# A change to a kernel

A Trainium2 kernel in raw Bass. Each change is traced through the code before it is run; then its result is given, and at the end why.

## The inputs

From the reference program:

~~~python
D_MODEL = 1024
BATCH = 1
SEQ = 512
DEPTH = 1
DEC_BATCH = 1
DEC_SEQ = 1024
PAST_LEN = 128
RMS_EPS = 1e-6
ATT_HEADS = 4
ATT_QK_DIM = 64
ATT_V_DIM = 2 * ATT_QK_DIM
ATT_WIDTH = ATT_HEADS * ATT_V_DIM
ROPE_DIM = ATT_QK_DIM // 4
ROPE_THETA = 500000.0
Q_BLOCK = 128
SSM_HEADS = 8
SSM_HEAD_DIM = 64
SSM_WIDTH = SSM_HEADS * SSM_HEAD_DIM
SSM_GROUPS = 2
SSM_STATE = 128
CONV_WIDTH = 5
CHUNK = 128
DT_MIN = 0.001
DT_MAX = 0.1
MIX_WIDTH = ATT_WIDTH + SSM_WIDTH
Q_COLS = ATT_HEADS * 2 * ATT_QK_DIM
K_COLS = ATT_HEADS * 2 * ATT_QK_DIM
V_COLS = ATT_WIDTH
Z_COLS = SSM_WIDTH
XBC_COLS = SSM_WIDTH + 2 * SSM_GROUPS * SSM_STATE
DT_COLS = 2 * SSM_HEADS
IN_COLS = Q_COLS + K_COLS + V_COLS + Z_COLS + XBC_COLS + DT_COLS
IN_SPLITS = (Q_COLS, Q_COLS + K_COLS, Q_COLS + K_COLS + V_COLS,
             Q_COLS + K_COLS + V_COLS + Z_COLS,
             Q_COLS + K_COLS + V_COLS + Z_COLS + XBC_COLS)
N_EXPERTS = 16
EXPERT_FF = 1024
CAPACITY_FACTOR = 2
~~~

The reference program's inputs, by name, type and shape:

~~~text
x_prompt: float32 [1, 512, 1024]
x_sample: float32 [1, 1024, 1024]
norm1_g: float32 [1, 1024]
w_in: float32 [1, 1024, 3088]
lam_qk: float32 [1, 4, 64]
attn_sub_g: float32 [1, 128]
conv_w: float32 [1, 5, 1024]
conv_b: float32 [1, 1024]
dt_bias: float32 [1, 2, 8]
a_log: float32 [1, 2, 8]
d_skip: float32 [1, 8]
ssm_norm_g: float32 [1, 512]
w_out: float32 [1, 1024, 1024]
norm2_g: float32 [1, 1024]
w_router: float32 [1, 1024, 16]
w_gate: float32 [1, 16, 1024, 1024]
w_up: float32 [1, 16, 1024, 1024]
w_down: float32 [1, 16, 1024, 1024]
final_g: float32 [1024]
~~~

## The kernel

This version passes the check below. Parts that the changes do not touch are left out, as marked.

~~~python
from contextlib import ExitStack
import concourse.bass as bass
from concourse import mybir
ALU = mybir.AluOpType
ACT = mybir.ActivationFunctionType
AX = mybir.AxisListType
F32 = mybir.dt.float32
F32R = mybir.dt.float32r
BF16 = mybir.dt.bfloat16
U32 = mybir.dt.uint32
P = 128
D = 1024
KT = D // P
CW = 256
BLK = 512
TPB = BLK // P
EPS = 1e-6
# ... lines 18 to 20 left out
NE = 16
# ... lines 22 to 25 left out
NT = 12
# ... lines 27 to 29 left out
ECH = 12
# ... lines 31 to 34 left out
for _name, _w in (("conv_w", 40), ("conv_b", 8), ("d_skip", 4), ("ssm_g", 4), ("sub_g", 1), ("dt_bias", 16),
                  ("a_log", 16), ("lam", 256), ("router", KT * NE)):
# ... lines 37 to 41 left out
class Order:
    def __init__(self, engine, sem):
        self.engine, self.sem, self.n = engine, sem, 0
    def step(self, ins):
        self.n += 1
        ins.then_inc(self.sem, 1)
    def wait(self):
        self.engine.wait_ge(self.sem, self.n)
    def link(self, ins):
        self.step(ins)
        self.wait()
def hybrid_encoder(nc, x, w_in, w_out, w_moe, params, consts, rope, gains, y):
# ... lines 54 to 56 left out
    def at(name, kb, shape, dt=F32):
        return nc.alloc_sbuf_tensor_at(name, shape, dt, offset=base + int(kb * KB) // 32 * 32)
    def sem(name):
        return ctx.enter_context(nc.semaphore(name))
    with ctx:
# ... lines 62 to 71 left out
        S0 = 160.25
        conv_acc = [at("conv_acc0", S0, [P, 1024]), at("conv_acc1", 124, [P, 1024])]
        cos_t = at("cos_t", S0 + 4, [P, BLK])
        sin_t = at("sin_t", S0 + 6, [P, BLK])
        stage = at("stage", S0 + 8, [P, 2, BLK])
        tmp = at("tmp", S0 + 12, [P, 2, BLK])
        xin = at("xin", S0 + 16, [P, 2, D])
# ... lines 79 to 82 left out
        wgtT = at("wgtT", S0 + 16, [P, 2, 1024])
        oatt = at("oatt", S0, [P, 8, 512])
        xf = at("xf", 48, [P, 8, 2, 512])
        state = [at("state_f", 96, [P, 8, 512]), at("state_b", 112, [P, 8, 512])]
        xs = at("xs", S0, [P, 2, 2, 512])
        btok = at("btok", S0 + 8, [P, 2, 256])
        scan_t = [at("scan_f", S0 + 10, [P, 512]), at("scan_b", 188.5, [P, 512])]
        er, cr = [[at(f"{name}{s}", 16 + 16 * i + 8 * (1 - FIRST_OUT_CHUNK[s] % 2), [P, 4, 512]) for s in range(2)]
                  for i, name in enumerate(("er", "cr"))]
        dr = at("dr", S0, [P, 3, 512])
        lr = at("lr", S0 + 6, [P, 3, 512])
        mr = at("mr", S0 + 12, [P, 4, 512])
        zin = at("zin", S0 + 20, [P, 2, 512])
        sq = at("sq", S0, [P, 8, BLK])
        mix_hi = at("mix_hi", 48, [P, KT, 1024], F32R)
        mix_lo = at("mix_lo", 96, [P, KT, 1024], F32R)
        x2 = at("x2", 128, [P, 8, D])
        h2 = at("h2", S0, [P, 4, D])
        h2T = at("h2T", 84, [P, 2, KT, P])
        gain2 = at("gain2", 92, [P, D])
        aff = at("aff", 80, [P, P])
        aff2 = at("aff2", 80.5, [P, P])
        lgT = at("lgT", 124, [NE, 1024])
        affT = at("affT", 120, [NE, 1024])
        xe_s = at("xe_s", 48, [P, D])
        xe_p = at("xe_p", 52, [P, D])
# ... lines 109 to 114 left out
        ye_s = at("ye_s", 88, [P, D])
        ye_p = at("ye_p", 92, [64, D])
# ... lines 117 to 119 left out
        wraw_x = at("wraw_x", S0, [P, 2, KT * CW])
        old = (MOE_CHUNK % 2, 1 - MOE_CHUNK % 2)
        moe_raw = [wraw[:, old[0], :], wraw[:, old[1], :], wraw_x[:, 0, :], wraw_x[:, 1, :]]
        moe_hi = [whi[:, old[0]], whi[:, old[1]], whi_x[:, 0], whi_x[:, 1]]
        moe_lo = [wlo[:, old[0]], wlo[:, old[1]], wlo_x[:, 0], wlo_x[:, 1]]
# ... lines 125 to 132 stand in the diff
        cst = at("cst", 190.5, [P, NCST])
        par = at("par", 194, [P, NPAR])
        o = 194 + NPAR * 4 / KB + 0.1
        small = at("small", o, [P, 8, NT])
# ... lines 137 to 143 left out
        topv = at("topv", o + 0.9, [NE, TOK])
        topi = at("topi", o + 1.65, [NE, TOK], U32)
        topf = at("topf", o + 2.4, [NE, TOK])
        o += 0.75
        gate_s = at("gate_s", o + 2.4, [P, NE])
        gate_p = at("gate_p", o + 2.5, [64, NE])
        idx_s = at("idx_s", o + 2.6, [P, NE], U32)
        idx_p = at("idx_p", o + 2.7, [64, NE], U32)
        gcur_s = at("gcur_s", o + 2.8, [P, 1])
        gcur_p = at("gcur_p", o + 2.85, [64, 1])
        gi_s = at("gi_s", o + 2.9, [P, 1], U32)
        gi_p = at("gi_p", o + 2.95, [64, 1], U32)
# ... lines 156 to 163 stand in the diff
        psum = ctx.enter_context(nc.psum_tensor("psum", [P, 8 * 512], F32))
        pb = [psum[:, i * 512:(i + 1) * 512] for i in range(8)]
        z_dram = nc.dram_tensor("z_scratch", (3, P, 4, BLK), F32).ap()
        h2_dram = nc.dram_tensor("h2_scratch", (NT * P, D), F32).ap()
        acc_dram = nc.dram_tensor("acc_scratch", (NT * P, D), F32).ap()
# ... lines 169 to 171 left out
        def p_(name, i=None, n=None):
            a, b = PAR[name]
            return par[:, a:b] if i is None else par[:, a + i:a + i + (n or 1)]
# ... lines 175 to 220 left out
        xs_in, xp_in = sem("xs_in"), sem("xp_in")
        xturn, xhi_done, xlo_done = sem("xturn"), sem("xhi_done"), sem("xlo_done")
        tile_done, red_done, silu_done, hm_done = sem("tile_done"), sem("red_done"), sem("silu_done"), sem("hm_done")
# ... lines 224 to 232 stand in the diff
        block = ctx.enter_context(nc.Block())
        def block_tile(b):
            return {0: 0, 1: TPB, 2: 0}[b]
# ... lines 236 to 250 left out
        def turned(kk):
            return pb[6 + kk % 2].rearrange("p (k n) -> p k n", k=2)[:, :, 0:TOK]
        def used(j):
# ... lines 254 to 265 stand in the diff
        def chunk_split(eng, e, j):
            eng.wait_ge(w_lo_done, e * ECH + MOE_CHUNK + j + 1)
        Q_PIECES = ((0, 0), (0, 1), (1, 1), (1, 0))
# ... lines 269 to 272 left out
        def phase(eng, n, but=None):
            for s in (phase_act, phase_dve, phase_pool):
                if s is not but:
                    eng.wait_ge(s, n)
        @block.sync
        def _(sp):
            sp.dma_start(cst[:, :], consts).then_inc(cst_in, 16)
            sp.dma_start(par[:, :], params).then_inc(par_in, 16)
            def load(g, src):
                if g >= 2:
                    sp.wait_ge(w_lo_done, g - 1)
                sp.dma_start(wraw[:, g % 2, :], src).then_inc(raw_in[g % 2], 16)
            sp.wait_ge(xin_in[1], 16)
# ... lines 286 to 293 left out
            phase(sp, 13)
            for i in (2, 3):
                sp.dma_start(moe_raw[i], w_moe[i]).then_inc(moe_raw_in[i][0], 16)
            def load_moe(e, j):
                sp.wait_ge(w_lo_done, e * ECH + (MOE_CHUNK + j + 1))
                i = ECH * ((j + 4) // ECH) + moe_src[(j + 4) % ECH]
# ... lines 300 to 338 stand in the diff
            own = Order(pool, own_pool)
            def load_tile(t):
                if t >= 2:
# ... lines 342 to 345 left out
            pool.dma_start(gain[:, :], gains[0]).then_inc(gain_in, 16)
            for s, (t0, nt, blocks, cap) in enumerate(SEQS):
                ph = 7 * s
                L = nt * P
# ... lines 350 to 380 left out
                def k_lo(h, halves):
                    for c_ in halves:
                        pool.wait_ge(khi_done, 2 * (HEADS * s + h) + c_ + 1)
                        rows, other = slice(64 * c_, 64 * c_ + 64), slice(64 * (1 - c_), 64 * (1 - c_) + 64)
                        pool.tensor_tensor(khl[other, h % 2, c_, 0:L], kT[rows, h, 0:L],
                                           khl[rows, h % 2, c_, 0:L].bitcast(F32), ALU.subtract
                                           ).then_inc(klo_done, 1)
                def q_lo(a, pieces):
                    h, i = (4 * a) // nt, (4 * a) % nt
                    for c_, half in pieces:
                        pool.wait_ge(qhi_done, 4 * (t0 + a) + Q_PIECES.index((c_, half)) + 1)
                        rows = slice(64 * c_, 64 * c_ + 64)
                        pool.tensor_tensor(qhl[64 * half:64 * half + 64, a % 2, 2 + c_, :],
                                           qT[rows, h, i * P:i * P + BLK],
                                           qhl[rows, a % 2, c_, :].bitcast(F32), ALU.subtract).then_inc(qlo_done, 1)
# ... lines 396 to 404 left out
                for cc in range(nt):
# ... lines 406 to 409 left out
                    for d in range(2):
                        ins = pool.tensor_tensor(
# ... lines 412 to 418 left out
                for cc in range(nt):
# ... lines 420 to 426 left out
                    if 1 <= ch - 1 <= nt - 2:
# ... lines 428 to 432 left out
                        pool.tensor_tensor(state[1][:, ch - 2, :], state[1][:, ch - 2, :], scan_t[1][:, :],
                                           ALU.add).then_inc(scan_b_done, 1)
# ... lines 435 to 447 left out
                for k in range(6):
                    pool.wait_ge(mix_hi_done, KT * s + k + 1)
                    src = qT[:, k, 0:L] if k < 4 else xbc[:, k - 4, 2:2 + L]
                    pool.tensor_tensor(mix_lo[:, k, 0:L], src, mix_hi[:, k, 0:L].bitcast(F32), ALU.subtract)
# ... lines 452 to 461 left out
                for j in range(nt):
# ... lines 463 to 466 left out
                    pool.dma_start(acc_dram[t * P:(t + 1) * P, :], x2[:, j, :]).then_inc(x2_out[t % 4], 16)
# ... lines 468 to 477 left out
            def gather(e1, first=False):
# ... lines 479 to 481 left out
                pool.tensor_tensor(pmark[:, 0:1], pmark[:, 1:2], pmark[:, 2:3], ALU.add).then_inc(adds_done, 1)
                pool.indirect_dma_start(out=xe_s[:, :], out_offset=None, in_=h2_dram,
                                        in_offset=bass.IndirectOffsetOnAxis(ap=gi_s[:, 0:1], axis=0)
                                        ).then_inc(xs_in, 16)
                pool.indirect_dma_start(out=xe_p[0:64, :], out_offset=None, in_=h2_dram,
                                        in_offset=bass.IndirectOffsetOnAxis(ap=gi_p[:, 0:1], axis=0)
                                        ).then_inc(xp_in, 16)
            def expert(e):
                pool.wait_ge(xturn, (e + 1) * 4)
                gather(e + 1)
                pool.wait_ge(cur_ready, e + 1)
# ... lines 493 to 501 stand in the diff
                                        ).then_inc(sc_s, 16)
                pool.indirect_dma_start(out=acc_dram, in_=ye_p[:, :], in_offset=None, compute_op=ALU.add,
                                        out_offset=bass.IndirectOffsetOnAxis(ap=si_p[:, 0:1], axis=0)
                                        ).then_inc(sc_p, 16)
                pool.wait_ge(sc_s, e * 16 + 16)
                pool.wait_ge(sc_p, e * 16 + 16)
                pool.wait_ge(scattered, e + 1)
                pool.tensor_tensor(pmark[:, 3:4], pmark[:, 1:2], pmark[:, 2:3], ALU.add).then_inc(scattered, 1)
            pool.memset(pmark[:, :], 0.0).then_inc(own_pool, 1)
            pool.memset(pmark2[:, :], 0.0).then_inc(scattered, 1)
            own.n += 1
# ... lines 513 to 539 stand in the diff
                                    ).then_inc(end_out, 16)
            pool.wait_ge(end_done, 2)
            pool.indirect_dma_start(out=y, in_=xe_s[:, :], in_offset=None, out_offset=rows_at(gi_s)
# ... lines 543 to 545 left out
        def _(act):
# ... lines 547 to 553 left out
            def rms(t):
                act.wait_ge(xin_in[t % 2], 16 * (t // 2 + 1))
                act.activation(junk[:, :], xin[:, t % 2, :], ACT.Square, accum_out=small[:, 0, t:t + 1]
                               ).then_inc(ss_done, 1)
                act.wait_ge(ms_done, t + 1)
                act.activation(small[:, 2, t:t + 1], small[:, 1, t:t + 1], ACT.Sqrt).then_inc(rms_done, 1)
# ... lines 560 to 589 left out
            for s, (t0, nt, blocks, cap) in enumerate(SEQS):
                ph = 7 * s
                L = nt * P
                if s:
                    phase(act, ph, phase_act)
                for b in blocks:
# ... lines 596 to 603 left out
                    for m in range(NM):
# ... lines 605 to 611 left out
                        src = pb[m % 4][:, :]
                        tok = block_tile(b) * P
                        if m < 8:
                            ins = act.activation(xbc[:, m, 2 + tok:2 + tok + BLK], src, ACT.Copy)
                        elif m < 20 or m == 24:
# ... lines 617 to 619 left out
                            ins = act.activation(stage[:, r % 2, :], src, ACT.Copy, scale=0.125 if m < 12 else 1.0)
                        else:
# ... lines 622 to 624 left out
                            ins = act.activation(tmp[:, m % 2, :], src, ACT.Silu)
# ... lines 626 to 683 left out
                use_table(ACT.Sqrt)
                squares(act, s, nt - 1)
                act.wait_ge(osum_done, s + 1)
                act.activation(asum[:, 2, 0:4 * nt], asum[:, 1, 0:4 * nt], ACT.Sqrt).then_inc(orms_done, 1)
# ... lines 688 to 723 left out
                for n4 in range(4 * nt):
# ... lines 725 to 731 left out
                    for hh in range(4):
                        col = (nt - 1 - cc) * 16 + 8 * d + 4 * g + hh
                        ins = act.activation(lr[:, n % 3, hh * P:(hh + 1) * P], dr[:, n % 3, hh * P:(hh + 1) * P],
                                             ACT.Exp, bias=dts[:, 7, col:col + 1])
# ... lines 736 to 744 left out
                use_table(ACT.Sqrt)
# ... lines 746 to 748 left out
                act.activation(dts[:, 1, 0:2 * nt], dts[:, 0, 0:2 * nt], ACT.Sqrt).then_inc(nrms_done, 1)
# ... lines 750 to 759 left out
                for i in range(nt + 4):
                    if i < nt:
# ... lines 762 to 764 left out
                        act.activation(junk[:, :], x2[:, i, :], ACT.Square, accum_out=small[:, 0, i:i + 1]
                                       ).then_inc(ss2_done, 1)
                    if 1 <= i <= nt:
                        act.wait_ge(ms2_done, t0 + i)
                        act.activation(small[:, 2, i - 1:i], small[:, 1, i - 1:i], ACT.Sqrt).then_inc(rms2_done, 1)
# ... lines 770 to 790 left out
            def turned_out(n, pairs):
                for kk in pairs:
                    act.wait_ge(xturn, n * 4 + kk + 1)
# ... lines 794 to 804 stand in the diff
                    act.wait_ge((end_s, end_p)[i], half + 1)
                    src, out = ((xe_s[:, cols], small[:, 4, 2 + half:3 + half]),
                                (xe_p[0:64, cols], small[0:64, 4, 4 + half:5 + half]))[i]
                if squared(n) > 1:
                    act.wait_ge(fss, squared(n) - 1)
                act.activation(junk[0:src.shape[0], 0:src.shape[1]], src, ACT.Square, accum_out=out).then_inc(fss, 1)
            def roots(n, src, out):
# ... lines 812 to 833 stand in the diff
                    if not (last and j >= ECH - 2):
                        i = j + 2
                        landed, before = moe_raw_in[i % 4]
                        act.wait_ge(landed, e * (16 * ECH // 4) + 16 * (before + i // 4 + 1))
                        act.wait_ge(tile_done, e * TILES + 2 + (used(j - 2) if j >= 2 else 0))
                        act.activation(moe_hi[i % 4], moe_raw[i % 4].rearrange("p (k n) -> p k n", k=KT), ACT.Copy
# ... lines 840 to 853 left out
                        final_stage(e, j)
                    if j in (9, 11) and last:
                        half = (j - 9) // 2
# ... lines 857 to 870 stand in the diff
                        act.wait_ge(tile_done, e * TILES + 2 + used(j))
                        if half == 0:
                            act.wait_ge(cur_ready, e + 1)
                        act.activation(tp[:, half, :], bank_p[64:P, :], ACT.Copy).then_inc(tp_done, 1)
                        act.activation(ye_s[:, half * BLK:(half + 1) * BLK], bank_s, ACT.Copy,
                                       scale=gcur_s[:, 0:1]).then_inc(ys_done, 1)
                    if j == 9 and not last:
# ... lines 878 to 886 stand in the diff
            own = Order(dve, own_dve)
            tt, ts, stt = dve.tensor_tensor, dve.tensor_scalar, dve.scalar_tensor_tensor
# ... lines 889 to 894 left out
            def normed(t):
                dve.wait_ge(ss_done, t + 1)
                ts(small[:, 1, t:t + 1], small[:, 0, t:t + 1], 1.0 / D, EPS, ALU.mult, ALU.add).then_inc(ms_done, 1)
                dve.wait_ge(rms_done, t + 1)
                own.link(dve.reciprocal(small[:, 3, t:t + 1], small[:, 2, t:t + 1]))
                stt(out=xin[:, t % 2, :], in0=xin[:, t % 2, :], scalar=small[:, 3, t:t + 1], in1=gain[:, :],
# ... lines 901 to 913 left out
            def chosen(s):
                cols = slice(128 * s, 128 * s + SEQS[s][3])
                own.link(dve.tensor_copy(topf[:, cols], topi[:, cols]))
                own.link(ts(topf[:, cols], topf[:, cols], float(SEQS[s][0] * P), None, ALU.add))
# ... lines 918 to 922 left out
            own.link(dve.tensor_reduce(lamt[:, 0:2], conv_acc[0][:, 0:128].rearrange("p (i j) -> p i j", i=2), AX.X,
                                       ALU.add))
            own.link(ts(lamt[:, 8:9], p_("sub_g"), 1.0 - LAM_INIT, None, ALU.mult))
            dve.wait_ge(own_act, 3)
            own.link(tt(lamt[:, 4:5], lamt[:, 2:3], lamt[:, 3:4], ALU.subtract))
            own.link(ts(lamt[:, 6:7], lamt[:, 4:5], LAM_INIT, -1.0, ALU.add, ALU.mult))
            own.link(ts(stat[:, 1, :], stat[:, 0, :], -1.0, None, ALU.mult))
# ... lines 930 to 933 left out
            for s, (t0, nt, blocks, cap) in enumerate(SEQS):
                ph = 7 * s
                L = nt * P
                if s:
                    phase(dve, ph, phase_dve)
                own.step(dve.memset(xbc[:, :, 0:2], 0.0))
                own.link(dve.memset(xbc[:, :, 2 + L:4 + L], 0.0))
                for b in blocks:
# ... lines 942 to 949 left out
                    def second_step(m):
# ... lines 951 to 953 left out
                        if m < 16:
# ... lines 955 to 960 left out
                            own.step(tt(tmp[:, 0, :], st, cos_t[:, :], ALU.mult))
# ... lines 962 to 964 left out
                            tt(dst, tmp[:, 0, :], tmp[:, 1, :], ALU.add).then_inc(rot_out, 1)
                        elif m < 20:
# ... lines 967 to 976 left out
                    for m in range(NM):
# ... lines 978 to 984 left out
                        if b == blocks[-1] and 2 <= m < 10:
# ... lines 986 to 990 left out
                            own.link(ts(acc[:, 0:L], xbc[:, i, 0:L], p_("conv_w", 5 * i), None, ALU.mult))
                            for w in range(1, 5):
                                ins = stt(out=acc[:, 0:L], in0=xbc[:, i, w:w + L], scalar=p_("conv_w", 5 * i + w),
                                          in1=acc[:, 0:L], op0=ALU.mult, op1=ALU.add)
# ... lines 995 to 1011 left out
                def dt_step(i):
                    if i == 0:
                        own.link(tt(grid(5), grid(6), rep(p_("dt_bias")), ALU.add))
                        own.link(ts(dts[:, 1, sl], dts[:, 5, sl], -1.0, None, ALU.mult))
                        tt(dts[:, 1, sl], dts[:, 5, sl], dts[:, 1, sl], ALU.min).then_inc(dt_v, 1)
                    elif i == 1:
                        dve.wait_ge(dt_a, 3 * s + 1)
                        ts(dts[:, 3, sl], dts[:, 2, sl], 1.0, None, ALU.add).then_inc(dt_v, 1)
                    else:
                        dve.wait_ge(dt_v, 4 * s + 2)
                        own.step(ts(dts[:, 8, sl], dts[:, 3, sl], -1.0, None, ALU.add))
                        own.link(dve.reciprocal(dts[:, 9, sl], dts[:, 3, sl]))
# ... lines 1024 to 1026 left out
                        own.link(tt(dts[:, 8, sl], dts[:, 8, sl], dts[:, 4, sl], ALU.add))
                        own.link(ts(dts[:, 5, sl], dts[:, 5, sl], 0.0, None, ALU.max))
                        own.link(tt(dts[:, 5, sl], dts[:, 5, sl], dts[:, 8, sl], ALU.add))
                        tt(grid(6), grid(5), rep(stat[:, 1, :]), ALU.mult).then_inc(dt_v, 1)
                def weights(w):
# ... lines 1032 to 1034 left out
                    own.link(dve.reciprocal(rsum[:, 2 * (w % 8):2 * (w % 8) + 2], ostat[:, 1, o2:o2 + 2]))
                    own.link(stt(out=ostat[:, 2, o2:o2 + 1], in0=ostat[:, 1, o2:o2 + 1],
                                 scalar=rsum[:, 2 * (w % 8) + 1:2 * (w % 8) + 2], in1=lamt[:, 6:7],
                                 op0=ALU.mult, op1=ALU.mult))
                    stt(out=sl[:, 0, 0:L], in0=sl[:, 1, 0:L], scalar=ostat[:, 2, o2:o2 + 1], in1=sl[:, 0, 0:L],
                        op0=ALU.mult, op1=ALU.add).then_inc(wg_done, 1)
# ... lines 1041 to 1046 left out
                def summed(a):
                    h, i = (4 * a) // nt, (4 * a) % nt
                    dve.wait_ge(o_squared, t0 + a + 1)
                    dve.tensor_reduce(asum[:, 0, 0:4 * nt].rearrange("p (t h) -> p t h", h=4)[:, i:i + 4, h],
                                      osq[:, :].rearrange("p (t n) -> p t n", t=4), AX.X, ALU.add
                                      ).then_inc(o_summed, 1)
                for c_ in range(2):
                    dve.wait_ge(khi_done, 2 * HEADS * s + c_ + 1)
                    rows, other = slice(64 * c_, 64 * c_ + 64), slice(64 * (1 - c_), 64 * (1 - c_) + 64)
                    tt(khl[other, 0, c_, 0:L], kT[rows, 0, 0:L], khl[rows, 0, c_, 0:L].bitcast(F32), ALU.subtract
# ... lines 1057 to 1076 left out
                ts(asum[:, 1, 0:4 * nt], asum[:, 0, 0:4 * nt], 1.0 / P, EPS, ALU.mult, ALU.add).then_inc(osum_done, 1)
                dve.wait_ge(orms_done, s + 1)
                own.link(dve.reciprocal(asum[:, 3, 0:4 * nt], asum[:, 2, 0:4 * nt]))
# ... lines 1080 to 1088 left out
                own.step(ts(grid(7)[:, :, 0:8], cs[:, 0:8 * nt].rearrange("p (t n) -> p t n", n=8), -1.0, None,
                            ALU.mult))
                own.step(ts(grid(7)[:, :, 8:16], cs[:, 64:64 + 8 * nt].rearrange("p (t n) -> p t n", n=8), -1.0, None,
                            ALU.mult))
                own.link(dve.tensor_copy(dts[:, 3, sl], cs[:, 128:128 + W]))
                tt(dts[:, 4, sl], dts[:, 3, sl], dts[:, 7, sl], ALU.add).then_inc(dt_v, 1)
                dve.wait_ge(dt_a, 3 * s + 3)
                for cc in range(nt + 1):
# ... lines 1097 to 1105 left out
                    if ch >= 1:
# ... lines 1107 to 1110 left out
                        own.link(tt(state[0][:, ch + 1, :], state[0][:, ch + 1, :], scan_t[0][:, :], ALU.add))
                end()
                phase(dve, ph + 3, phase_dve)
                def masked(n4):
# ... lines 1115 to 1118 left out
                    tt(dr[:, n % 3, :].rearrange("p (h l) -> p h l", h=4),
                       row_bank(n).rearrange("p (h l) -> p h l", h=4),
                       c("neg_b" if d else "neg_f").unsqueeze(1).to_broadcast([P, 4, P]), ALU.add
                       ).then_inc(d_done, 1)
                def combined(cc):
# ... lines 1124 to 1126 left out
                    for jj in range(4):
                        own.step(stt(out=xbc[:, jj, tk], in0=xbc[:, jj, tk], scalar=p_("d_skip", jj),
                                     in1=pb[4 + cc % 2][:, jj * P:(jj + 1) * P], op0=ALU.mult, op1=ALU.add))
# ... lines 1130 to 1156 left out
                ts(dts[:, 0, 0:2 * nt], pb[0][:, 0:2 * nt], 1.0 / 256, EPS, ALU.mult, ALU.add).then_inc(nms_done, 1)
                dve.wait_ge(nrms_done, s + 1)
                dve.reciprocal(dts[:, 2, 0:2 * nt], dts[:, 1, 0:2 * nt]).then_inc(ninv_done, 1)
                for q in range(2 * nh):
                    g, hf = q // nh, q % nh
                    dve.wait_ge(nrow_done, (4 if s else 0) + q + 1)
                    for i in range(2):
                        a = xbc[:, 2 * g + i, 2 + hf * BLK:2 + (hf + 1) * BLK]
                        stt(out=a, in0=a, scalar=p_("ssm_g", 2 * g + i), in1=pb[1 + q][:, :], op0=ALU.mult,
# ... lines 1166 to 1171 left out
                def residual(jo, i):
# ... lines 1173 to 1177 left out
                    tt(a, a, pb[u % 4][:, 0:CW], ALU.add).then_inc(op_out, 1)
# ... lines 1179 to 1187 left out
                for i in range(nt + 2):
                    if i >= 2:
# ... lines 1190 to 1192 left out
                        own.link(dve.reciprocal(small[:, 3, j:j + 1], small[:, 2, j:j + 1]))
# ... lines 1194 to 1196 left out
                        stt(out=h2[:, t % 4, :], in0=x2[:, j, :], scalar=small[:, 3, j:j + 1], in1=gain2[:, :],
# ... lines 1198 to 1200 left out
                    if 1 <= i <= nt:
                        dve.wait_ge(ss2_done, t0 + i)
                        ts(small[:, 1, i - 1:i], small[:, 0, i - 1:i], 1.0 / D, EPS, ALU.mult, ALU.add
# ... lines 1204 to 1207 left out
                dve.tensor_copy(lgT[:, 0:L], psum[0:NE, 2048:2048 + L]).then_inc(rt_v, 1)
                dve.wait_ge(rt_p, 2 * s + 1)
                lg = pb[0][:, sl].rearrange("p (t n) -> p t n", n=NE)
                af = aff[:, sl].rearrange("p (t n) -> p t n", n=NE)
                own.link(dve.tensor_reduce(aff2[:, 0:nt], lg, AX.X, ALU.max))
                tt(af, lg, aff2[:, 0:nt].unsqueeze(2).to_broadcast([P, nt, NE]), ALU.subtract).then_inc(rt_v, 1)
                dve.wait_ge(rt_a, s + 1)
                own.link(dve.tensor_reduce(aff2[:, 16:16 + nt], af, AX.X, ALU.add))
                own.link(dve.reciprocal(aff2[:, 32:32 + nt], aff2[:, 16:16 + nt]))
                tt(af, af, aff2[:, 32:32 + nt].unsqueeze(2).to_broadcast([P, nt, NE]), ALU.mult).then_inc(rt_v, 1)
                dve.wait_ge(rt_p, 2 * s + 2)
                for q in range(L // 512):
                    own.step(dve.tensor_copy(affT[:, q * 512:(q + 1) * 512], pb[2 + q][0:NE, :]))
# ... lines 1221 to 1231 left out
                for i, (gate, idx) in enumerate(((gate_s, idx_s), (gate_p, idx_p))):
                    n = SEQS[i][3]
                    own.step(dve.tensor_copy(gate[:, :], pb[4 + i][0:n, 0:NE]))
                    own.link(dve.tensor_copy(idx[:, :], pb[4 + i][0:n, 16:16 + NE]))
# ... lines 1236 to 1243 left out
            def next_indices(e1):
                dve.tensor_copy(gi_s[:, :], idx_s[:, bass.ds(e1, 1)])
                dve.tensor_copy(gi_p[:, :], idx_p[:, bass.ds(e1, 1)]).then_inc(idx_ready, 1)
# ... lines 1247 to 1251 left out
            def mean_squares(a, b):
                ts(small[:, 1, a:b], small[:, 0, a:b], 1.0 / D, EPS, ALU.mult, ALU.add).then_inc(fms, 1)
            def roots_in(n, a, b):
                dve.wait_ge(frms, n)
                own.link(dve.reciprocal(small[:, 3, a:b], small[:, 2, a:b]))
            def final_norm(t):
# ... lines 1258 to 1291 stand in the diff
                dve.wait_ge(end_in, 32)
                if i == 0:
                    dve.wait_ge(tile_done, e * TILES + 2 + 16 + (1 if half == 0 else 4))
                    stt(out=xe_s[:, cols], in0=bank_s, scalar=gcur_s[:, 0:1], in1=xe_s[:, cols],
                        op0=ALU.mult, op1=ALU.add).then_inc(end_s, 1)
                else:
                    dve.wait_ge(tp_done, e * 2 + half + 1)
                    own.link(tt(ye_p[:, cols], bank_p[0:64, :], tp[:, half, :], ALU.add))
                    stt(out=xe_p[0:64, cols], in0=ye_p[:, cols], scalar=gcur_p[:, 0:1], in1=xe_p[0:64, cols],
                        op0=ALU.mult, op1=ALU.add).then_inc(end_p, 1)
            def expert(e, last, unrolled=True):
                for j in range(ECH):
                    if j == 0 and not last:
                        dve.wait_ge(xs_in, e * 16 + 16)
                        dve.wait_ge(xp_in, e * 16 + 16)
# ... lines 1307 to 1314 stand in the diff
                        dve.wait_ge(scattered, e + 1)
                        dve.wait_ge(ys_done, e * 2 + 1)
                        dve.tensor_copy(gcur_s[:, :], gate_s[:, bass.ds(e, 1)])
                        dve.tensor_copy(gcur_p[:, :], gate_p[:, bass.ds(e, 1)])
                        dve.tensor_copy(si_s[:, :], idx_s[:, bass.ds(e, 1)])
                        dve.tensor_copy(si_p[:, :], idx_p[:, bass.ds(e, 1)]).then_inc(cur_ready, 1)
                    if not (last and j >= ECH - 2):
                        i = j + 2
                        dve.wait_ge(w_hi_done, e * ECH + MOE_CHUNK + i + 1)
                        tt(moe_lo[i % 4], moe_raw[i % 4].rearrange("p (k n) -> p k n", k=KT),
                           moe_hi[i % 4].bitcast(F32), ALU.subtract).then_inc(w_lo_done, 1)
                    if j < 8:
                        for ft in range(2):
                            dve.wait_ge(tile_done, e * TILES + 2 + 2 * j + ft + 1)
                            dve.tensor_reduce((ur if j % 2 else gr)[:, ft, :],
                                              pb[2 * (j % 2) + ft][:, 0:2 * TOK].rearrange("p (a n) -> p n a", a=2),
                                              AX.X, ALU.add).then_inc(red_done, 1)
# ... lines 1332 to 1348 left out
                        final_stage(e, j)
                    if j in (9, 11) and last:
                        half = (j - 9) // 2
# ... lines 1352 to 1365 stand in the diff
                                dve.wait_ge(fss, squared(16 + n))
# ... lines 1367 to 1373 stand in the diff
                    elif j in (9, 11):
                        half = (j - 9) // 2
                        dve.wait_ge(tp_done, e * 2 + half + 1)
                        a = ye_p[:, half * BLK:(half + 1) * BLK]
                        tt(a, down_banks(half)[1][0:64, :], tp[:, half, :], ALU.add).then_inc(half_added, 1)
                        dve.wait_ge(half_added, e * 2 + half + 2)
                        ts(a, a, gcur_p[:, 0:1], None, ALU.mult).then_inc(yp_done, 1)
                    if j == 9 and not last:
                        turned_out(e + 1, (2, 3))
# ... lines 1383 to 1392 stand in the diff
            mm = pe.matmul
            pe.wait_ge(cst_in, 16)
# ... lines 1395 to 1411 left out
            for s, (t0, nt, blocks, cap) in enumerate(SEQS):
                ph = 7 * s
                L = nt * P
# ... lines 1415 to 1543 left out
                def rows_of(n4):
# ... lines 1545 to 1548 left out
                    for hh in range(4):
                        col = (nt - 1 - cc) * 16 + 8 * d + 4 * g + hh
                        last = mm(row_bank(n)[:, hh * P:(hh + 1) * P],
                                  dts[:, 6, col:col + 1].to_broadcast([P, P]), c("cum_b" if d else "cum_f"),
# ... lines 1553 to 1592 left out
                for q in range(2 * nh):
                    g, hf = q // nh, q % nh
                    pe.wait_ge(sq_done, 2 * ((4 if s else 0) + q + 1))
                    for j in range(TPB):
                        col = 2 * (TPB * hf + j) + g
                        for i in range(2):
                            last = mm(pb[0][:, col:col + 1], sq[:, 2 * q + i, j * P:(j + 1) * P], c("ones")[:, 0:1],
# ... lines 1600 to 1602 left out
                for q in range(2 * nh):
                    g, hf = q // nh, q % nh
                    for j in range(TPB):
                        col = 2 * (TPB * hf + j) + g
                        last = mm(pb[1 + q][:, j * P:(j + 1) * P], dts[:, 2, col:col + 1].to_broadcast([P, P]),
# ... lines 1608 to 1624 left out
                for i in range(nt + 4):
# ... lines 1626 to 1638 left out
                    if i >= 4:
                        j = i - 4
                        pe.wait_ge(h2T_out, 2 * (t0 + j) + 2)
                        for k in range(KT):
                            last = mm(psum[0:NE, 2048 + j * P:2048 + (j + 1) * P], p_("router", k * NE, NE),
# ... lines 1644 to 1649 left out
                for i in range(nt):
                    last = pe.transpose(pb[0][:, i * NE:(i + 1) * NE], lgT[:, i * P:(i + 1) * P], ident[0:NE, 0:NE])
# ... lines 1652 to 1655 left out
                for i in range(nt):
                    last = pe.transpose(pb[2 + i // 4][0:NE, (i % 4) * P:(i % 4 + 1) * P], aff[:, i * NE:(i + 1) * NE],
# ... lines 1658 to 1660 left out
            for i in range(2):
                n = SEQS[i][3]
                cols = slice(128 * i, 128 * i + n)
                pe.transpose(pb[4 + i][0:n, 0:NE], topv[:, cols], ident[0:NE, 0:NE])
                last = pe.transpose(pb[4 + i][0:n, 16:16 + NE], topf[:, cols], ident[0:NE, 0:NE])
# ... lines 1666 to 1681 left out
            def expert(e, last_one):
                pe.wait_ge(xlo_done, e * 4 + 4)
                for j in range(8):
                    hi, lo = moe_hi[j % 4], moe_lo[j % 4]
                    pe.wait_ge(w_lo_done, e * ECH + MOE_CHUNK + j + 1)
                    if j == 1:
                        pe.wait_ge(ys_done, e * 2 + 1)
                        pe.wait_ge(half_added, e * 2 + 1)
                    for ft in range(2):
                        q = 2 * j + ft
                        pe.wait_ge(red_done, e * 16 + q + 1)
                        bank = pb[2 * (j % 2) + ft]
                        cols = slice(ft * P, (ft + 1) * P)
                        for k in range(KT):
                            mm(bank[:, 0:2 * TOK], hi[:, k, cols], xT[:, k, :], start=(k == 0), stop=False)
                            last = mm(bank[:, 0:TOK], lo[:, k, cols], xT[:, k, 0:TOK], start=False,
                                      stop=(k == KT - 1))
                        last.then_inc(tile_done, 1)
                if not last_one:
                    turn(e + 1, (0, 1))
                pe.wait_ge(hlo_done, e * 8 + 6)
                pe.wait_ge(red_done, e * 16 + 20)
                for half in range(2):
                    hi, lo = down_hi[half], down_lo[half]
                    bank_s, bank_p = down_banks(half)
                    pe.wait_ge(w_lo_done, e * ECH + MOE_CHUNK + 10 + 2 * half)
                    def down_sample():
                        for k in range(KT):
                            if half == 0 and k == 6:
                                pe.wait_ge(hlo_done, e * 8 + 8)
                            last = split3(bank_s, hid[:, k, 0:P], hid[:, k, 256:384], hi[:, :, k, :], lo[:, :, k, :],
                                          k == 0, k == KT - 1)
                        last.then_inc(tile_done, 1)
                    def down_prompt():
                        for k in range(KT):
                            mm(bank_p, hid[:, k, P:256], hi[:, :, k, :], start=(k == 0), stop=False)
                            last = mm(bank_p, hid[:, k, P:256], lo[:, :, k, :], start=False, stop=(k == KT - 1))
                        last.then_inc(tile_done, 1)
                    if last_one and half:
                        down_prompt()
                        down_sample()
                    else:
                        down_sample()
                        down_prompt()
                    if half == 0 and not last_one:
                        turn(e + 1, (2, 3))
            turn(0, range(4))
            with pe.Fori(0, NE - 1) as e:
                expert(e, False)
            expert(NE - 1, True)
# ... lines 1732 to 1793 left out
~~~

## The check

Each version is built for the chip and then run in the instruction-level simulator with its race detector on. The run must end, and the outputs must be finite and agree with the reference within bounds. A version can fail by a data race, a semaphore race, a deadlock, NaN or inf, wrong values, a read of memory that it has not written, or a refusal by the build. The simulator fills memory that was never written with NaN and refuses most reads of bytes that still belong to an earlier tile.

## Change 1, to the kernel above

~~~diff
--- before.py
+++ after.py
@@ -125,8 +125,7 @@
         down_hi, down_lo = (whi, whi_x), (wlo, wlo_x)
         moe_src = [8 + old[j - 8] if j in (8, 9) else j for j in range(ECH)]
         fin = at("fin", 100, [P, 7, D])
-        fix_s = at("fix_s", S0 + 16, [P, D])
-        fix_p = at("fix_p", S0 + 20, [64, D])
+        fin2 = at("fin2", S0 + 16, [P, 2, D])
         gain = at("gain", 184.5, [P, D])
         junk = at("junk", 188.5, [P, D], BF16)
         osq = at("osq", 188.5, [P, 512])
@@ -156,8 +155,6 @@
         si_s = at("si_s", o + 3.0, [P, 1], U32)
         si_p = at("si_p", o + 3.05, [64, 1], U32)
         pmark2 = at("pmark2", o + 3.3, [1, 8])
-        fi_s = at("fi_s", o + 3.4, [P, 1], U32)
-        fi_p = at("fi_p", o + 3.45, [64, 1], U32)
         pmark = at("pmark", o + 3.2, [1, 8])
         mark = at("mark", o + 3.1, [1, 16])
         mark2 = at("mark2", o + 4.7, [1, 16])
@@ -224,9 +221,8 @@
         hhi_done, hlo_done = sem("hhi_done"), sem("hlo_done")
         ys_done, tp_done, yp_done = sem("ys_done"), sem("tp_done"), sem("yp_done")
         sc_s, sc_p = sem("sc_s"), sem("sc_p")
-        y_in = [sem(f"y_in{i}") for i in range(4)]
+        y_in = [sem(f"y_in{i}") for i in range(6)]
         fss, fms, frms, fy, y_out = sem("fss"), sem("fms"), sem("frms"), sem("fy"), sem("y_out")
-        fix_in, fixed, fix_out = sem("fix_in"), sem("fixed"), sem("fix_out")
         end_in, end_s, end_p, end_done, end_out = (sem("end_in"), sem("end_s"), sem("end_p"), sem("end_done"),
                                                    sem("end_out"))
         half_added, adds_done, scattered = sem("half_added"), sem("adds_done"), sem("scattered")
@@ -254,12 +250,11 @@
             return 2 * (j + 1) if j < 8 else 16 + 2 * ((j - 8) // 2 + 1)
         def row_bank(n):
             return pb[(2, 3, 6, 7)[n % 4]]
-        LATE = NE - 2
         def final_tile(t):
-            if t < 11:
-                return fin[:, t % 7, :]
-            return moe_raw[0][:, 0:D]
-        norm_order = ((0, 1, 2, 3), (12, 13, 4), (5, 6, 7, 8), (14, 15, 9, 10, 11), (16, 17))
+            if t < 9:
+                return fin[:, t, :] if t < 7 else fin2[:, t - 7, :]
+            return moe_raw[(t - 9) // 2][:, D * ((t - 9) % 2):D * ((t - 9) % 2 + 1)]
+        norm_order = ((0, 1, 2, 3), (4, 5, 6, 7), (14, 15, 8, 9, 10, 11), (16, 17))
         def squared(n):
             order = [i for group in norm_order for i in group]
             return order.index(n) + 1
@@ -300,39 +295,28 @@
                 sp.dma_start(moe_raw[j % 4], w_moe[bass.ds(e * ECH + i, 1), :, :].rearrange("a p n -> (a p) n")
                              ).then_inc(moe_raw_in[j % 4][0], 16)
             def load_final(t):
-                if t == 7:
-                    sp.wait_ge(y_out, 16 * 4)
-                if t >= 4:
-                    sp.wait_ge(fss, squared(t - 4))
-                sp.dma_start(final_tile(t), acc_dram[t * P:(t + 1) * P, :]).then_inc(y_in[t % 4], 16)
+                if t >= 6:
+                    sp.wait_ge(fss, squared(t - 6))
+                sp.dma_start(final_tile(t), acc_dram[t * P:(t + 1) * P, :]).then_inc(y_in[t % 6], 16)
             def store_final(t):
                 sp.wait_ge(fy, t + 1)
                 sp.dma_start(y[t * P:(t + 1) * P, :], final_tile(t)).then_inc(y_out, 16)
-            with sp.Fori(0, LATE) as e:
+            with sp.Fori(0, NE - 1) as e:
                 for j in range(ECH):
                     load_moe(e, j)
-            for j in range(ECH):
-                load_moe(LATE, j)
-                if j == 5:
-                    sp.wait_ge(scattered, LATE + 1)
-                for t in {5: (0, 1), 6: (2,), 7: (3,)}.get(j, ()):
-                    load_final(t)
             last = NE - 1
             for j in range(ECH - 4):
                 chunk_split(sp, last, j)
                 sp.dma_start(moe_raw[j % 4], w_moe[last * ECH + moe_src[j + 4]]).then_inc(moe_raw_in[j % 4][0], 16)
-                if j < 4:
-                    store_final(j)
                 if j == 5:
                     sp.wait_ge(scattered, last + 1)
-                if j >= 5:
-                    load_final(j - 1)
-            for j in (8, 9, 10):
+                for t in {5: (0,), 6: (1,), 7: (2, 3)}.get(j, ()):
+                    load_final(t)
+            for j in (8, 9):
                 chunk_split(sp, last, j)
-                for t in ((7, 8), (9,), (10, 11))[j - 8]:
+                for t in ((4, 5, 6), (7, 8, 9, 10, 11))[j - 8]:
                     load_final(t)
-            sp.wait_ge(fix_out, 32)
-            for t in range(4, NT):
+            for t in range(NT):
                 store_final(t)
         @block.gpsimd
         def _(pool):
@@ -493,9 +477,6 @@
                 pool.wait_ge(ys_done, e * 2 + 3)
                 pool.wait_ge(yp_done, e * 2 + 2)
                 pool.wait_ge(adds_done, e * 2 + 2)
-                if e is LATE:
-                    for i in range(4):
-                        pool.wait_ge(y_in[i], 16)
                 pool.tensor_tensor(pmark[:, 0:1], pmark[:, 1:2], pmark[:, 2:3], ALU.add).then_inc(adds_done, 1)
                 pool.indirect_dma_start(out=acc_dram, in_=ye_s[:, :], in_offset=None, compute_op=ALU.add,
                                         out_offset=bass.IndirectOffsetOnAxis(ap=si_s[:, 0:1], axis=0)
@@ -513,27 +494,15 @@
             own.wait()
             gather(0, True)
             pool.dma_start(gain[:, :], gains[2]).then_inc(gain_in, 16)
-            with pool.Fori(0, LATE) as e:
+            with pool.Fori(0, NE - 1) as e:
                 expert(e)
-            expert(LATE)
             def rows_at(ap):
                 return bass.IndirectOffsetOnAxis(ap=ap[:, 0:1], axis=0)
-            pool.indirect_dma_start(out=fix_s[:, :], out_offset=None, in_=acc_dram, in_offset=rows_at(si_s)
-                                    ).then_inc(fix_in, 16)
-            pool.indirect_dma_start(out=fix_p[:, :], out_offset=None, in_=acc_dram, in_offset=rows_at(si_p)
-                                    ).then_inc(fix_in, 16)
             pool.wait_ge(xturn, 4 * NE)
             pool.indirect_dma_start(out=xe_s[:, :], out_offset=None, in_=acc_dram, in_offset=rows_at(gi_s)
                                     ).then_inc(end_in, 16)
             pool.indirect_dma_start(out=xe_p[0:64, :], out_offset=None, in_=acc_dram, in_offset=rows_at(gi_p)
                                     ).then_inc(end_in, 16)
-            pool.wait_ge(y_out, 16 * 4)
-            pool.wait_ge(fixed, 1)
-            pool.indirect_dma_start(out=y, in_=fix_s[:, :], in_offset=None, out_offset=rows_at(fi_s)
-                                    ).then_inc(fix_out, 16)
-            pool.wait_ge(fixed, 2)
-            pool.indirect_dma_start(out=y, in_=fix_p[:, :], in_offset=None, out_offset=rows_at(fi_p)
-                                    ).then_inc(fix_out, 16)
             pool.wait_ge(y_out, 16 * NT)
             pool.wait_ge(end_done, 1)
             pool.indirect_dma_start(out=y, in_=xe_p[0:64, :], in_offset=None, out_offset=rows_at(gi_p)
@@ -794,11 +763,8 @@
                     act.activation(xT[:, 2 * kk:2 * kk + 2, 0:TOK], turned(kk), ACT.Copy).then_inc(xhi_done, 1)
             def final_square(n):
                 if n < NT:
-                    act.wait_ge(y_in[n % 4], 16 * (n // 4 + 1))
+                    act.wait_ge(y_in[n % 6], 16 * (n // 6 + 1))
                     src, out = final_tile(n), small[:, 0, n:n + 1]
-                elif n < 14:
-                    act.wait_ge(fix_in, 32)
-                    src, out = ((fix_s[:, :], small[:, 4, 0:1]), (fix_p[:, :], small[0:64, 4, 1:2]))[n - 12]
                 else:
                     half, i = (0, 0, 1, 1)[n - 14], (0, 1, 1, 0)[n - 14]
                     cols = slice(half * BLK, (half + 1) * BLK)
@@ -812,22 +778,12 @@
                 act.wait_ge(fms, n)
                 act.activation(out, src, ACT.Sqrt).then_inc(frms, 1)
             def final_stage(e, j):
-                for n in {(LATE, 6): (0,), (LATE, 7): (1,), (LATE, 8): (2, 3), (LATE + 1, 6): (12, 13),
-                          (LATE + 1, 7): (4,)}.get((e, j), ()):
+                if j == 9:
+                    roots(1, small[:, 1, 0:4], small[:, 2, 0:4])
+                for n in {7: (0,), 8: (1, 2, 3), 9: (4, 5, 6, 7)}.get(j, ()):
                     final_square(n)
-                if (e, j) == (LATE, 9):
-                    roots(1, small[:, 1, 0:4], small[:, 2, 0:4])
-                if (e, j) == (LATE + 1, 8):
-                    act.wait_ge(fms, 2)
-                    act.activation(small[:, 6, 0:1], small[:, 5, 0:1], ACT.Sqrt)
-                    act.activation(small[0:64, 6, 1:2], small[0:64, 5, 1:2], ACT.Sqrt)
-                    roots(2, small[:, 1, 4:5], small[:, 2, 4:5])
-                    final_square(5)
-                    final_square(6)
-                if (e, j) == (LATE + 1, 9):
-                    final_square(7)
-                    final_square(8)
-                    roots(3, small[:, 1, 5:9], small[:, 2, 5:9])
+                if j == 9:
+                    roots(2, small[:, 1, 4:8], small[:, 2, 4:8])
             def expert(e, last, unrolled=True):
                 act.activation(mark2[0:1, 15:16], mark2[0:1, 0:1], ACT.Silu)
                 for j in range(ECH):
@@ -857,14 +813,14 @@
                         act.wait_ge(tile_done, e * TILES + 2 + 16 + (2 if half == 0 else 3))
                         act.activation(tp[:, half, :], down_banks(half)[1][64:P, :], ACT.Copy).then_inc(tp_done, 1)
                         if half == 0:
-                            for n in norm_order[3]:
+                            for n in norm_order[2]:
                                 final_square(n)
-                            roots(4, small[:, 1, 9:NT], small[:, 2, 9:NT])
+                            roots(3, small[:, 1, 8:NT], small[:, 2, 8:NT])
                         else:
                             final_square(16)
-                            roots(5, small[0:64, 5, 5:6], small[0:64, 6, 5:6])
+                            roots(4, small[0:64, 5, 5:6], small[0:64, 6, 5:6])
                             final_square(17)
-                            roots(6, small[:, 5, 3:4], small[:, 6, 3:4])
+                            roots(5, small[:, 5, 3:4], small[:, 6, 3:4])
                     elif j in (9, 11):
                         half = (j - 9) // 2
                         bank_s, bank_p = down_banks(half)
@@ -878,9 +834,8 @@
                         turned_out(e + 1, (2, 3))
             split(MOE_CHUNK + 1)
             turned_out(0, range(4))
-            with act.Fori(0, LATE) as e:
+            with act.Fori(0, NE - 1) as e:
                 expert(e, False, False)
-            expert(LATE, False)
             expert(NE - 1, True)
         @block.vector
         def _(dve):
@@ -1258,34 +1213,14 @@
                 stt(out=final_tile(t), in0=final_tile(t), scalar=small[:, 3, t:t + 1], in1=gain[:, :],
                     op0=ALU.mult, op1=ALU.mult).then_inc(fy, 1)
             def final_stage(e, j):
-                if (e, j) == (LATE, 8):
+                if j == 9:
                     dve.wait_ge(fss, squared(3))
                     mean_squares(0, 4)
-                if (e, j) == (LATE, 9):
                     roots_in(1, 0, 4)
-                if e == LATE and j >= 9:
-                    for t in ((0,), (1, 2), (3,))[j - 9]:
+                    for t in range(4):
                         final_norm(t)
-                if (e, j) == (LATE + 1, 7):
-                    dve.wait_ge(fss, squared(4))
-                    ts(small[:, 5, 0:1], small[:, 4, 0:1], 1.0 / D, EPS, ALU.mult, ALU.add)
-                    ts(small[0:64, 5, 1:2], small[0:64, 4, 1:2], 1.0 / D, EPS, ALU.mult, ALU.add)
-                    mean_squares(4, 5)
-                if (e, j) == (LATE + 1, 8):
-                    dve.wait_ge(frms, 2)
-                    own.step(dve.reciprocal(small[:, 7, 0:1], small[:, 6, 0:1]))
-                    own.step(dve.reciprocal(small[0:64, 7, 1:2], small[0:64, 6, 1:2]))
-                    roots_in(2, 4, 5)
-                    for rows, a, col in ((P, fix_s, 0), (64, fix_p, 1)):
-                        stt(out=a[:, :], in0=a[:, :], scalar=small[0:rows, 7, col:col + 1],
-                            in1=gain[0:rows, :], op0=ALU.mult, op1=ALU.mult).then_inc(fixed, 1)
-                    final_norm(4)
-                if (e, j) == (LATE + 1, 9):
-                    dve.wait_ge(fss, squared(8))
-                    mean_squares(5, 9)
-                    roots_in(3, 5, 9)
-                    final_norm(5)
-                    final_norm(6)
+                    dve.wait_ge(fss, squared(7))
+                    mean_squares(4, 8)
             def end_half(e, half, i):
                 bank_s, bank_p = down_banks(half)
                 cols = slice(half * BLK, (half + 1) * BLK)
@@ -1307,8 +1242,6 @@
                         next_indices(e + 1)
                     if j == 7 and last:
                         dve.wait_ge(ys_done, e * 2 + 1)
-                        dve.tensor_copy(fi_s[:, :], idx_s[:, LATE:LATE + 1])
-                        dve.tensor_copy(fi_p[:, :], idx_p[:, LATE:LATE + 1])
                         dve.tensor_copy(gcur_s[:, :], gate_s[:, e:e + 1])
                         own.link(dve.tensor_copy(gcur_p[:, :], gate_p[:, e:e + 1]))
                     elif j == 7:
@@ -1352,14 +1285,15 @@
                         for i in (0, 1) if half == 0 else (1, 0):
                             end_half(e, half, i)
                         if half == 0:
-                            final_norm(7)
-                            final_norm(8)
+                            roots_in(2, 4, 8)
+                            for t in range(4, 8):
+                                final_norm(t)
                             dve.wait_ge(fss, squared(11))
                             own.step(ts(small[:, 5, 2:3], small[:, 4, 2:3], 1.0 / D, EPS, ALU.mult, ALU.add))
                             own.step(ts(small[0:64, 5, 4:5], small[0:64, 4, 4:5], 1.0 / D, EPS, ALU.mult, ALU.add))
-                            mean_squares(9, NT)
-                            roots_in(4, 9, NT)
-                            for t in range(9, NT):
+                            mean_squares(8, NT)
+                            roots_in(3, 8, NT)
+                            for t in range(8, NT):
                                 final_norm(t)
                         else:
                             for n, (rows, a, col) in enumerate(((64, xe_p, 5), (P, xe_s, 3))):
@@ -1367,7 +1301,7 @@
                                 stt(out=small[0:rows, 5, col:col + 1], in0=small[0:rows, 4, col:col + 1],
                                     scalar=1.0 / D, in1=small[0:rows, 5, col - 1:col], op0=ALU.mult, op1=ALU.add
                                     ).then_inc(fms, 1)
-                                dve.wait_ge(frms, 5 + n)
+                                dve.wait_ge(frms, 4 + n)
                                 own.link(dve.reciprocal(small[0:rows, 7, col:col + 1], small[0:rows, 6, col:col + 1]))
                                 stt(out=a[0:rows, :], in0=a[0:rows, :], scalar=small[0:rows, 7, col:col + 1],
                                     in1=gain[0:rows, :], op0=ALU.mult, op1=ALU.mult).then_inc(end_done, 1)
@@ -1383,10 +1317,9 @@
             next_indices(0)
             split(MOE_CHUNK + 1)
             turned_out(0, range(4))
-            with dve.Fori(0, LATE) as e:
+            with dve.Fori(0, NE - 1) as e:
                 expert(e, False, False)
             dve.wait_ge(gain_in, 16 * 4)
-            expert(LATE, False)
             expert(NE - 1, True)
         @block.tensor
         def _(pe):
~~~

### Trace

1. Hunks in diff order.
   - `fix_s`/`fix_p` give way to `fin2` at S0+16, [P, 2, D].
   - `fi_s`/`fi_p` are removed.
   - `y_in` grows from 4 to 6 semaphores; `fix_in`, `fixed` and `fix_out` go.
   - `final_tile` and `norm_order` are rewritten.
   - sync: loops over 15 experts, loads tiles only during expert 15, and stores after all loads.
   - gpsimd: the `y_in` wait before the expert 14 scatter, the fix gathers and the fix scatters go.
   - ACT: `y_in[n % 6]`, a new `final_stage`, `roots` renumbered 1 to 5.
   - DVE: the matching renumbering and new tile ranges; the `fi` copies go.
   - ACT, DVE and Pool loops now cover experts 0 to 14.

2. Space of `fin2`. S0+16 is 176.25 KiB, 180480 bytes from base, a multiple of 32. Its 8192 bytes end at 188672. `gain` starts at 184.5 KiB, 188928. `wraw_x` starts at 164096, holds 16384 bytes and ends at 180480. So `fin2` touches neither. The removed pair covered the same columns, except partitions 64 to 127 of the second 4 KiB. `wgtT` is a user there from the earlier phases, and `phase(sp, 13)` stands on the loading queue first.

3. Tile map. t=0..6 go to `fin[:, t]`, 100 to 128 KiB. t=7, 8 go to `fin2`. t=9 and 10 are columns 0:1024 and 1024:2048 of `moe_raw[0]`; t=11 is columns 0:1024 of `moe_raw[1]`. A raw slot holds KT*CW = 2048 elements, so these fit, and no two tiles share bytes.

4. Do tiles 9 to 11 overwrite weights still in use? In expert 15 slot 0 last holds chunk 8, and slot 1 chunk 9. The loads follow `chunk_split(sp, last, 9)`, which waits for w_lo_done of e*ECH + MOE_CHUNK + 10. DVE increments to that value after the subtraction for i=9, at j=7, and that subtraction waited on `w_hi_done` for chunk 9, so ACT's read is over too. Chunk 8 was one step earlier. Chunks 10 and 11 are in slots 2 and 3. No overlap in time.

5. Is `acc_dram` complete when read? `scattered` starts with one increment from the `pmark2` memset, and each of experts 0 to 14 adds one. After expert 14 it is 16, and sync waits for last + 1 = 16 before `load_final(0)`. That increment comes after Pool's waits sc_s, sc_p >= 14*16+16. The Trainium skill's DMA page says that the full completion count means the data has landed. The removed `y_in` wait protected early reads of tiles 0 to 3 from expert 14's scatter; those early reads are gone as well. Expert 15 does not scatter into `acc_dram`.

6. `y_in` by hand. Semaphore 0 serves t=0 and 6, up to semaphore 5 for t=5 and 11. Load 6 waits fss >= squared(0) = 1, load 7 waits 2, load 10 waits squared(4) = 5, load 11 waits 6. Each such square first waited for 16 on the same semaphore, so two loads never fill one count together. ACT's `16 * (n // 6 + 1)` gives 16, then 32. Each matches.

7. `fss` positions: 0..3 give 1..4, 4..7 give 5..8, 14 and 15 give 9 and 10, 8..11 give 11..14, 16 and 17 give 15 and 16. ACT issues: j=7 square 0; j=8 squares 1, 2, 3; j=9 squares 4..7; then 14, 15, 8..11; at j=11 16, 17. The same order, so `squared(n) - 1` is always already reachable. The call site's condition is left out; the printed loop calls pass `unrolled=False`.

8. Can ACT at j=7 stall for ever on tile 0? Sync needs w_lo_done for chunk 5 (DVE j=3) and `scattered` 16, which rests on expert 14's results alone. Tiles 2 and 3 need chunk 7, DVE j=5. Tiles 4..6 need chunk 8 and 7..11 chunk 9, whose high part ACT makes at the top of j=7, before its `final_stage` call. No loop forms.

9. The ACT/DVE exchange at j=9. ACT issues chunk 11's high split first, then `roots(1)` waits fms 1. DVE splits chunk 11, waits fss 4, posts fms 1, waits frms 1, norms 0..3, waits fss 8. ACT meanwhile squares 4..7, whose loads need at most fss 2, for load 7. DVE then posts fms 2, and `roots(2)` proceeds. PE's second down half needs w_lo_done for chunk 11, already posted. This closes.

10. After it: DVE `end_half` 0 and 1 release squares 14 and 15, with ACT's `tp` copy ahead of them. DVE `roots_in(2, 4, 8)` finds frms 2. It waits fss 14, posts fms 3; ACT `roots(3)` gives frms 3; DVE norms 8..11. In half 1 the pair is fms 4/frms 4, then fms 5/frms 5, matching `frms, 4 + n`. The `small[:, 5, 2:3]` steps are covered by the link inside `roots_in(3, ...)`, so same-engine reads later are waited for.

11. In-place norms: a tile is rewritten only after fss 4, 8 or 14, all past ACT's read and the DMA arrival. `reciprocal` is linked before the `stt`. Columns of `small` are 0:4, 4:8, 8:12 with NT=12, without gap. `gain` holds gains[2] by the retained wait for 64.

12. Output. fy rises in order t=0..11, so `store_final(t)` waiting t+1 is exact. Stores come after all loads, and no load waits for a store. Pool waits y_out 192 before overwriting the chosen rows of `y`, so the two writers are ordered. The end gathers still follow xturn 64 and use `gi_s`, which DVE wrote for expert 15 in trip e=14.

13. Does removing the `fi` copies take a wait along? `ys_done` e*2+1 stays before the `gcur` writes: after expert 14 it reads 31, so ACT's uses of `gcur_s` are over. `own.link` stays on the last copy. Trip e=14 in a register loop reads with `bass.ds(e, 1)`, and `load_moe` reaches chunks e*12 + 12 to 15, within expert 15.

14. Every traced count meets its partner. The riskiest new access is tile 11 landing in `moe_raw[1]` right after chunk 9; `chunk_split(sp, last, 9)` closes it. What remains is the unprinted condition around `final_stage`. The forecast is a correct run.

Verdict before the run: it passes the check (chance of passing: 88 in 100).

### Result

The version passed the check. It also gave the right result on a Trainium2 chip.

## Why change 1 passed

A near version deadlocked:

~~~text
DeadlockException: Deadlock detected!
simulate(): machine quiescent with 49 timeline(s) still parked — deadlock:
  core 0 I-1140: parked on SemWait { wait: SyncWait { sync_type: semaphore, id: 234, ant_name: Some("y_out"), wait_mode: sem_ge_imm, wait_value: Some(192), wait_reg: None }, receive_overhead_ns: 8 }
  core 0 I-12888: parked on SemWait { wait: SyncWait { sync_type: semaphore, id: 109, ant_name: Some("w_lo_done"), wait_mode: sem_ge_imm, wait_value: Some(239), wait_reg: None }, receive_overhead_ns: 29 }
~~~

From that version to this one:

~~~diff
--- before.py
+++ after.py
@@ -779,8 +779,8 @@
                 act.activation(out, src, ACT.Sqrt).then_inc(frms, 1)
             def final_stage(e, j):
+                if j == 9:
+                    roots(1, small[:, 1, 0:4], small[:, 2, 0:4])
                 for n in {7: (0,), 8: (1, 2, 3), 9: (4, 5, 6, 7)}.get(j, ()):
                     final_square(n)
-                if j == 8:
-                    roots(1, small[:, 1, 0:4], small[:, 2, 0:4])
                 if j == 9:
                     roots(2, small[:, 1, 4:8], small[:, 2, 4:8])
~~~

The easiest place to break is the ACT/DVE exchange in expert 15. ACT's `roots(1, ...)` waits for `fms` 1, which DVE posts in `mean_squares(0, 4)` at j == 9. Before that call, DVE's own j=9 trip waits for `w_hi_done` of chunk 11 (i = j + 2). ACT makes that high part at the top of its j=9 trip. Here `if j == 9: roots(1, ...)` stands after it, so DVE can go on, and squares 0 to 3 have already given `fss` 4.

The near version called `roots(1, ...)` at j == 8. ACT then stops on `fms` 1 with chunk 11 unsplit, DVE stops at its chunk 11 wait, and `fms` 1 never comes. The rule is in the code: each engine's stream is in order, so a wait must not stand ahead of work its poster needs.

The message names neither of those two waits. The `w_lo_done` 239 wait is likely PE's `e * ECH + MOE_CHUNK + 10 + 2 * half` at half 1, 192 + MOE_CHUNK. That makes MOE_CHUNK 47, a value not printed. The `y_out` 192 wait is Pool's 16 * NT: no tile was normed, so no store was issued. Both would be consequences of the cycle.

The trace in hindsight. The forecast was right. Step 9 decided it: "ACT issues chunk 11's high split first, then `roots(1)` waits fms 1" is the order whose reversal stopped the near version. The recount agrees: loads 6 and 7 need `fss` 1 and 2, `squared(7)` is 8, `squared(11)` is 14, `scattered` is 16 after expert 14, and `fin2` ends at byte 188672. Step 7 and step 14 leave open the unprinted condition around `final_stage`; the pass settles it as harmless. Step 14 named tile 11 in `moe_raw[1]` as the riskiest access, while the near version broke at the exchange of step 9.

To carry over. When a handshake between two in-order engine streams is moved to another loop trip, list what the posting engine must receive before it posts, and check that whatever part of it comes from the waiting engine, directly or through other engines, is issued ahead of its wait.
